# A change to a kernel

A Trainium2 kernel in raw Bass. Each change is traced through the code before it is run; then its result is given, and at the end why.

## The inputs

From the reference program:

~~~python
D_MODEL = 1024
BATCH = 1
SEQ = 256
DEPTH = 1
CHUNK = 64
Q_BLOCK = 128
POOL_WINDOWS = (2, 4, 8, 16)
N_POOL_GROUPS = len(POOL_WINDOWS)
POOL_WIDTH = D_MODEL // 2
POOL_GROUP = POOL_WIDTH // N_POOL_GROUPS
N_HEADS = 4
HEAD_DIM = D_MODEL // 16
V_HEAD_DIM = 2 * HEAD_DIM
QK_WIDTH = N_HEADS * 2 * HEAD_DIM
ATTN_WIDTH = N_HEADS * V_HEAD_DIM
ROT_DIM = HEAD_DIM // 4
ROPE_THETA = 500000.0
N_BRANCHES = 2
IN_WIDTH = POOL_WIDTH + 2 * QK_WIDTH + ATTN_WIDTH + N_BRANCHES * D_MODEL
N_EXPERTS = 32
TOP_K = 4
D_EXPERT = D_MODEL
SWIGLU_LIMIT = 7.0
SWIGLU_ALPHA = 1.702
NORM_EPS = 1e-6
kernel_name = "hybrid_pool_diffattn_moe_block"
_drawn_inputs = setup_inputs
def setup_inputs(seed: int = 0) -> dict:
    key = jax.random.key(seed)
    ks = jax.random.split(key, 26)
    f32 = jnp.float32
    nrm = lambda k, shape, sc: jax.random.normal(k, shape, f32) * sc
    L, D, E, F = DEPTH, D_MODEL, N_EXPERTS, D_EXPERT
    return {
        "x": nrm(ks[0], (BATCH, SEQ, D), 1.0),
        "mix_norm_g": 1.0 + nrm(ks[1], (L, D), 0.05),
        "w_in": nrm(ks[2], (L, D, IN_WIDTH), D ** -0.5),
        "b_branch_gate": nrm(ks[3], (L, N_BRANCHES * D), 0.02),
        "pool_w": nrm(ks[4], (L, N_POOL_GROUPS, POOL_GROUP, POOL_GROUP), POOL_GROUP ** -0.5),
        "pool_scale": 1.0 + nrm(ks[5], (L, POOL_WIDTH), 0.1),
        "pool_up": nrm(ks[6], (L, POOL_WIDTH, D), POOL_WIDTH ** -0.5),
        "q_norm_g": 1.0 + nrm(ks[7], (L, HEAD_DIM), 0.05),
        "k_norm_g": 1.0 + nrm(ks[8], (L, HEAD_DIM), 0.05),
        "lambda_q1": nrm(ks[9], (L, HEAD_DIM), 0.1),
        "lambda_k1": nrm(ks[10], (L, HEAD_DIM), 0.1),
        "lambda_q2": nrm(ks[11], (L, HEAD_DIM), 0.1),
        "lambda_k2": nrm(ks[12], (L, HEAD_DIM), 0.1),
        "subln_g": 1.0 + nrm(ks[13], (L, V_HEAD_DIM), 0.05),
        "attn_up": nrm(ks[14], (L, ATTN_WIDTH, D), ATTN_WIDTH ** -0.5),
        "w_out": nrm(ks[15], (L, D, D), D ** -0.5),
        "ffn_norm_g": 1.0 + nrm(ks[16], (L, D), 0.05),
        "router_w": nrm(ks[17], (L, D, E), D ** -0.5),
        "router_b": nrm(ks[18], (L, E), 0.01),
        "exp_w_gate": nrm(ks[19], (L, E, D, F), D ** -0.5),
        "exp_b_gate": nrm(ks[20], (L, E, F), 0.02),
        "exp_w_up": nrm(ks[21], (L, E, D, F), D ** -0.5),
        "exp_b_up": nrm(ks[22], (L, E, F), 0.02),
        "exp_w_down": nrm(ks[23], (L, E, F, D), F ** -0.5),
        "exp_b_down": nrm(ks[24], (L, E, D), 0.02),
    }
def setup_inputs(seed=0):
    import zlib
    import numpy as np
    out = dict(_drawn_inputs(seed))
    spreads = {}
    factors = {'b_branch_gate': 3.16,
     'lambda_k1': 5.419,
     'exp_b_gate': 7.054,
     'exp_b_up': 8.0,
     'exp_b_down': 6.691}
    for name, (base, spread) in spreads.items():
        noise = np.random.default_rng([zlib.crc32(name.encode()), seed]).standard_normal(out[name].shape)
        drawn = base * np.exp(spread * noise) if base else spread * noise
        out[name] = __import__('jax').numpy.asarray(drawn.astype(out[name].dtype))
    for name, factor in factors.items():
        out[name] = (out[name] * factor).astype(out[name].dtype)
    return out
~~~

## The kernel

This version passes the check below. Parts that the changes do not touch are left out, as marked.

~~~python
from contextlib import ExitStack
import numpy as np
import concourse.bass as bass
from concourse import mybir
ALU = mybir.AluOpType
ACT = mybir.ActivationFunctionType
AX = mybir.AxisListType
F32 = mybir.dt.float32
F32R = mybir.dt.float32r
BF16 = mybir.dt.bfloat16
I32 = mybir.dt.int32
P = 128
D = 1024
S = 256
NT = S // P
NC = D // P
HEADS, HD, VD = 4, 64, 128
# ... lines 18 to 23 left out
E = 32
# ... lines 25 to 27 left out
LIMIT, ALPHA = 7.0, 1.702
# ... lines 29 to 31 left out
HALF = 512
SLOTS = 8
PIECE = NC * HALF
BLOCK = 64
ROUNDS = S // BLOCK
UNROLL = 5
STEPS = E // UNROLL
PIECES_PER_EXPERT = 6
MATRICES = 3
HOLDS = 5
HOLD = 2 * PIECE
ARENA = HOLD + 10896
C_IDENT, C_TRI, C_ONES, C_IOTA, C_INV, C_COS, C_SIN, C_MINUS, C_WIDTH = 0, 128, 256, 384, 448, 512, 528, 544, 545
R_MIXG, R_BGATE, R_PSCALE, R_SUBLN, R_FFNG, R_ROWS = 0, 32, 48, 52, 53, 61
def shape_constants():
# ... lines 47 to 50 left out
    c[:, C_IOTA:C_IOTA + BLOCK] = np.arange(BLOCK)
# ... lines 52 to 55 left out
    ang = np.arange(S, dtype=np.float32)[:, None] * inv[None, :]
# ... lines 57 to 60 left out
def build(nc, A, consts, out):
    with ExitStack() as ctx:
        def sb(name, shape, dt=F32):
            return ctx.enter_context(nc.sbuf_tensor(name, shape, dt))
        def sem(name):
            return ctx.enter_context(nc.semaphore(name))
        ps = ctx.enter_context(nc.psum_tensor("ps", [P, 8, HALF], F32))
# ... lines 68 to 77 left out
        ident = con[:, C_IDENT:C_IDENT + P]
        ones_f = con[:, C_ONES:C_ONES + P]
        iota = con[:, C_IOTA:C_IOTA + BLOCK]
        taken = [0]
        def part(n):
            at = taken[0]
            taken[0] += n
            assert taken[0] <= ARENA, taken[0]
            return arena[:, at:at + n]
        def rounded(at, n):
            return arena_r[:, at:at + n]
# ... lines 89 to 93 left out
        uT = part(NG * (S + PAD)).rearrange("p (g s) -> p g s", g=NG)
        places["p"] = taken[0]
        pT = part(NG * S).rearrange("p (g s) -> p g s", g=NG)
        sums = part(2 * (S + PAD)).rearrange("p (b s) -> p b s", b=2)
        prob = part(2 * 2 * S).rearrange("p (b m s) -> p b m s", b=2, m=2)
        diff = part(2 * S).rearrange("p (b s) -> p b s", b=2)
        diffT = part(2 * S).rearrange("p (b s) -> p b s", b=2)
# ... lines 101 to 113 left out
        hT = part(NC * S).rearrange("p (c s) -> p c s", c=NC)
        places["q"] = taken[0]
        qT = part(HEADS * S).rearrange("p (h s) -> p h s", h=HEADS)
        places["k"] = taken[0]
        kT = part(HEADS * S).rearrange("p (h s) -> p h s", h=HEADS)
        places["gate"] = taken[0]
        gate = part(2 * NC * S).rearrange("p (c s) -> p c s", c=2 * NC)
# ... lines 121 to 126 left out
        part_logit = part(S)
        of_expert = part(2 * E).rearrange("p (h e) -> p h e", h=2)
        def pair(hi, lo, chunks):
            return tuple(rounded(a, chunks * S).rearrange("p (c s) -> p c s", c=chunks) for a in (hi, lo))
        o_split = pair(places["q"], places["k"], HEADS)
        y_split = pair(places["u"], places["p"], NG)
        m_split = pair(places["gate"], places["gate"] + NC * S, NC)
        h_normed = gate[:, 0:NC, :]
        filler = rounded(places["gate"], P + HALF)
        junk = gate[:, NC:, :].rearrange("p (t c) s -> p t (c s)", t=NT)
        taken[0] = places["hT"]
        bias_raw = part(3 * HALF).rearrange("p (k n) -> p k n", k=3)
        bias_rows = rounded(places["hT"], 3 * HALF).rearrange("p (k n) -> p k n", k=3)
        bias_first = rounded(places["q"], 3 * HALF).rearrange("p (k n) -> p k n", k=3)
        h_in_flat = part(HALF)
        h_in = h_in_flat.rearrange("p (c h s) -> p c h s", c=4, h=2)
        junk2 = h_in_flat
        assert taken[0] == places["q"]
        x2T = part(NC * S).rearrange("p (c s) -> p c s", c=NC)
        taken[0] = places["q"]
        h_got = part(HALF)
        act_flat = part(HALF)
        actT = part(NC * BLOCK).rearrange("p (c h s) -> p c h s", c=4, h=2)
        y_e = part(HALF)
# ... lines 151 to 156 stand in the diff
        pickw = part(NT * 2 * BLOCK).rearrange("p (t h s) -> p t h s", t=NT, h=2)
        places["expert"] = taken[0]
        part(2 * P)
        next_e = rounded(places["expert"], P).rearrange("p (h s) -> p h s", h=2)
        this_e = rounded(places["expert"] + P, P).rearrange("p (h s) -> p h s", h=2)
        rank_tab = part(NT * ROUNDS * E).rearrange("p (t n) -> p t n", t=NT)
        comb_tab = part(NT * ROUNDS * E).rearrange("p (t n) -> p t n", t=NT)
        pickT = part(S)
        assert taken[0] <= places["x"]
        taken[0] = places["x"]
        g1 = part(HALF)
        sig = part(HALF)
        gs = part(HALF)
        u1 = part(HALF)
# ... lines 171 to 208 left out
        rows = [(R_MIXG, A["mix_norm_g"].rearrange("l (c p) -> (l c) p", p=P)),
                (R_BGATE, A["b_branch_gate"].rearrange("l (c p) -> (l c) p", p=P)),
                (R_PSCALE, A["pool_scale"].rearrange("l (c p) -> (l c) p", p=P)),
                (R_SUBLN, A["subln_g"]),
                (R_FFNG, A["ffn_norm_g"].rearrange("l (c p) -> (l c) p", p=P))]
        PARAMS = len(params)
# ... lines 215 to 223 stand in the diff
        x_in = [sem(f"x_in{t}") for t in range(NT)]
        x_again = sem("x_again")
        con_in = sem("con_in")
        rows_in = sem("rows_in")
        mix_in = sem("mix_in")
        q_in = [sem(f"q_in{q}") for q in range(3)]
# ... lines 230 to 302 left out
        pick_ready = sem("pick_ready")
        first_pick = sem("first_pick")
        gathered = sem("gathered")
        h_in_ready = sem("h_in_ready")
        g_ready = sem("g_ready")
        sig_ready = sem("sig_ready")
        act_ready = sem("act_ready")
        pick_T = sem("pick_T")
        pickT_ready = sem("pickT_ready")
        expert_step = sem("expert_step")
        hg_ready = sem("hg_ready")
        h_turned = sem("h_turned")
        act_T = sem("act_T")
        actT_ready = sem("actT_ready")
        y_ready = sem("y_ready")
# ... lines 318 to 320 left out
        scattered = sem("scattered")
# ... lines 322 to 328 left out
        def cut(w, half):
            return w[:, :, HALF * half:HALF * (half + 1)]
# ... lines 331 to 357 left out
        def hold(k):
            if k == 0:
                return hold_front.rearrange("p (h x) -> p h x", h=2)
            return ring[:, 2 * (k - 1):2 * k, :]
        def hold_chunks(k):
            return hold(k).rearrange("p h (c n) -> p h c n", c=4)
# ... lines 364 to 377 stand in the diff
            return ap[:, PIECE // PARTS * q:PIECE // PARTS * (q + 1)]
        units = [(t, h) for t in range(NT) for h in range(HEADS)]
        STEPS_ATT = len(units) + 2
        strips = ([("qkv", i) for i in range(6)] + [("u", g) for g in range(NG)]
                  + [("gate", c) for c in range(NC - 1)] + [("group", i) for i in range(2)] + [("gate", NC - 1)]
                  + [("pup", c) for c in range(NC)] + [("gate", NC + c) for c in range(NC)]
# ... lines 384 to 395 left out
                    GA_P + 1: ("gate", 7), PUP_P: ("pup", NC - 1), GB_P: ("gate", 11), GB_P + 1: ("gate", 15),
                    AUP_P: ("aup", NC - 1)}
            if n in last:
                strip_wait(eng, last[n])
            else:
                eng.wait_ge(wo_done, wo_count(1, n - WO_P))
# ... lines 402 to 408 stand in the diff
                    first_half, both_halves = 2 * (n - HOLDS) + 1, 2 * (n - HOLDS) + 2
                    sp.wait_ge(piece_done, of_round + (first_half if halved(n) else both_halves))
                elif not isinstance(r, int):
                    sp.wait_ge(piece_done, r * (E * PIECES_PER_EXPERT))
                elif n == 0:
# ... lines 414 to 423 stand in the diff
                    return
                by_half = "e (h p c) n -> p e h c n" if m == 2 else "e (p h c) n -> p e h c n"
                src = A[name][0].rearrange(by_half, p=P, h=2)[:, bass.ds(expert, 1)].rearrange("p e h c n -> p h (e c n)")
# ... lines 427 to 436 stand in the diff
                    load_matrix(r, 0, n)
                with sp.Fori(1, STEPS) as step:
                    for n in range(PASS):
                        load_matrix(r, step * UNROLL, n)
                for n in range(PASS * STEPS, MATRICES * E):
                    load_matrix(r, 0, n)
            sp.dma_start(xt[:, 0, :], A["x"][0, 0:P, :]).then_inc(x_in[0], 16)
            r0, src = rows[0]
            sp.dma_start(prow[r0:r0 + src.shape[0], :], src).then_inc(mix_in, 16)
            sp.dma_start(xt[:, 1, :], A["x"][0, P:S, :]).then_inc(x_in[1], 16)
# ... lines 447 to 449 left out
            for n, src in enumerate(front):
# ... lines 451 to 457 left out
                sp.dma_start(front_slot(n, wide=src.shape[1] == 4), src).then_inc(slot_in[n % LAND], 16)
                if n == PUP_P + LAND:
                    for k, name in enumerate(("exp_b_gate", "exp_b_up", "exp_b_down")):
                        for row in range(4):
                            half = row // 2
                            sp.dma_start(bias_raw[E * row:E * (row + 1), k, :],
                                         A[name][0][:, HALF * half:HALF * (half + 1)]).then_inc(bias_in, 16)
# ... lines 465 to 468 left out
            for n in range(HOLDS):
# ... lines 470 to 472 left out
            rounds = sp.value_load(rounds_i[0:1, 0:1], min_val=1, max_val=ROUNDS)
            with sp.If(rounds > 1):
                with sp.Fori(1, rounds) as r:
                    for n in range(HOLDS):
                        load_matrix(r, 0, n)
                    load_round(r)
            for i, (t, half) in enumerate(((0, 0), (0, 1), (1, 1))):
                part_cols = slice(HALF * half, HALF * (half + 1))
# ... lines 481 to 487 left out
        def _(pe):
            mm, tr = nc.tensor.matmul, nc.tensor.transpose
# ... lines 490 to 495 left out
            def mm3(dst, a, b, start, stop):
                mm(dst, a[0], b[1], start=start, stop=False)
                mm(dst, a[1], b[0], start=False, stop=False)
                return mm(dst, a[0], b[0], start=False, stop=stop)
            def both(ops, *at):
                return tuple(ap[at] for ap in ops)
# ... lines 502 to 506 left out
            for _ in range(8):
                mm(ps[:, 7, :], filler[:, 0:P], filler[:, P:P + HALF], start=True, stop=True)
            pe.wait_ge(con_in, 16)
            pe.wait_ge(mix_in, 16)
            tr(ps[:, 6, 0:NC], prow[0:NC, :], ident[0:NC, 0:NC]).then_inc(cols_T, 1)
            for t in range(NT):
                pe.wait_ge(x_in[t], 16)
                for q in range(2):
                    for c in range(4):
                        last = tr(ps[:, 2 + 2 * t + q, P * c:P * (c + 1)],
                                  xt[:, t, P * (4 * q + c):P * (4 * q + c + 1)], ident)
                    last.then_inc(h_T, 1)
            def spread_norm():
                pe.wait_ge(rows_in, 16 * 4)
                tr(ps[:, 1, R_BGATE:R_ROWS], prow[R_BGATE:R_ROWS, :],
                   ident[R_BGATE:R_ROWS, R_BGATE:R_ROWS]).then_inc(cols_T, 1)
                pe.wait_ge(diag_ready, NT)
                for k in range(NT):
                    last = mm(ps[:, 7, P * k:P * (k + 1)], ones_f, diag[:, k, :], start=True, stop=True)
# ... lines 526 to 531 left out
            for i, piece in enumerate((Q_P, K_P, V_P)):
                for t in range(NT):
# ... lines 534 to 538 left out
                    elif piece == K_P and t == 0:
                        pe.wait_ge(h_hi, 4)
                        pe.wait_ge(h_lo, 4)
                    for c in range(NC):
                        if piece == Q_P:
# ... lines 544 to 549 left out
                            last = mm(strip_bank(s), hT[:, c, tokens], front_slot(piece)[:, c, :],
# ... lines 551 to 557 left out
            for w in range(2):
                pe.wait_ge(qk_ready, NT * (w + 1))
                for t in range(NT):
                    for h in range(HEADS):
                        last = tr(ps[:, 4 + 2 * w + t, P * h:P * (h + 1)], qk_tok[:, w, t, P * h:P * (h + 1)], ident)
# ... lines 563 to 590 left out
            for step in range(STEPS_ATT):
                if step < len(units):
# ... lines 593 to 600 left out
                    for m in range(2):
                        b = 4 + 2 * (step % 2) + m
                        rows = slice(HD * m, HD * (m + 1))
                        mm(ps[:, b, 0:keys], qT[rows, h, P * t:P * (t + 1)], kT[rows, h, 0:keys],
                           start=True, stop=True)
                    for m in range(2):
                        b = 4 + 2 * (step % 2) + m
                        last = mm(ps[:, b, keys - CHUNK:keys], mask_q[:], mask_k[:],
                                  start=False, stop=True, skip_group_check=True)
# ... lines 610 to 613 left out
                if 1 <= step <= len(units):
# ... lines 615 to 618 left out
                    for kc in range(t + 1):
                        last = tr(ps[:, 2, P * kc:P * (kc + 1)], diff[:, (step - 1) % 2, P * kc:P * (kc + 1)], ident)
                    last.then_inc(diff_T, 1)
                if step >= 2:
# ... lines 623 to 629 left out
                    for kc in range(t + 1):
                        last = mm(ps[:, 3, VD * h:VD * (h + 1)], diffT[:, step % 2, P * kc:P * (kc + 1)],
                                  vtok[:, kc, VD * h:VD * (h + 1)], start=(kc == 0), stop=(kc == t))
                    last.then_inc(o_done, 1)
            def up(kind, piece, src):
                for m in range(NC):
                    strip_start((kind, m))
                    for k in range(4):
                        if m == 0:
                            split_wait(piece, k)
                        last = mm3(strip_bank((kind, m))[:, 0:S],
                                   both(split_slot(piece, wide=True), ALL, k, slice(P * m, P * (m + 1))),
                                   both(src, ALL, k), start=(k == 0), stop=(k == 3))
# ... lines 643 to 649 left out
            for t in range(NT):
                pe.wait_ge(o_normed, t + 1)
                for h in range(HEADS):
                    last = tr(ps[:, 2 + t, P * h:P * (h + 1)], otok[:, t, VD * h:VD * (h + 1)], ident)
# ... lines 654 to 659 left out
            def early_logits():
                pe.wait_ge(rw_ready, 1)
                pe.wait_ge(x2T_even, 2)
                for c in range(4):
                    last = mm(ps[E * c:E * (c + 1), 4, 0:S], rw[:, c, :], x2T[:, c, :], start=True, stop=True)
# ... lines 665 to 677 left out
            def turn_half(t, q):
                pe.wait_ge(x2_ready, wo_count(t, q))
                for c in range(4):
                    last = tr(ps[:, 2 * t + q, P * c:P * (c + 1)],
                              xt[:, t, P * (4 * q + c):P * (4 * q + c + 1)], ident)
                last.then_inc(x2_T, 1)
            def token_logits(t, q):
                for c in range(4 * q, 4 * q + 4):
                    last = mm(ps[:, 5 + t, 0:E], x2T[:, c, P * t:P * (t + 1)], rw[:, c, :],
                              start=False, stop=(c == NC - 1))
                return last
            def keep_clock(n, bank):
                pe.wait_ge(bias_ready, 1)
                for _ in range(n):
                    mm(ps[:, bank, :], bias_rows[:, 0, 0:P], bias_rows[:, 1, :], start=True, stop=True)
            def start_from_residual(t, half):
                mm(ps[:, 2 * t + half, :], ident, xt[:, t, HALF * half:HALF * (half + 1)], start=True, stop=True)
# ... lines 695 to 702 left out
            for t in range(NT):
                mm(ps[:, 5 + t, 0:E], part_logit[:, P * t:P * (t + 1)], four_rows, start=True, stop=False)
# ... lines 705 to 715 left out
            mm(ps[:, 5, 0:E], tri, chosen[:, 0, :], start=True, stop=True)
            mm(ps[:, 5, E:2 * E], ones, chosen[:, 0, :], start=True, stop=False)
            mm(ps[:, 5, E:2 * E], tri, chosen[:, 1, :], start=False, stop=True).then_inc(rank_done, 1)
            for t in range(NT):
                last = mm(ps[0:1, 7, 0:E], ones[:, 0:1], chosen[:, t, :], start=(t == 0), stop=(t == NT - 1))
# ... lines 721 to 723 left out
            def gather():
                for t in range(NT):
                    for half in range(2):
                        last = mm(ps[BLOCK * half:BLOCK * (half + 1), 6, :], pick[:, t, :],
                                  h2[:, t, HALF * half:HALF * (half + 1)], start=(t == 0), stop=(t == NT - 1))
                last.then_inc(gathered, 1)
            def turn(bank, src):
# ... lines 731 to 809 stand in the diff
            start_from_residual(1, 1)
            pe.wait_ge(pick_ready, 1)
            pe.wait_ge(hg_ready, 1)
            turn(6, h_got).then_inc(h_turned, 1)
            pe.wait_ge(rounds_ready, 1)
            rounds = pe.value_load(rounds_i[0:1, 0:1], min_val=1, max_val=ROUNDS)
# ... lines 816 to 829 stand in the diff
            act.dma_start(con[:], consts).then_inc(con_in, 16)
            for r0, src in rows[1:]:
                act.dma_start(prow[r0:r0 + src.shape[0], :], src).then_inc(rows_in, 16)
            act.dma_start(gain[:], A["ffn_norm_g"].rearrange("l (p h c) -> p (l h) c", h=2, p=P)).then_inc(gain_in, 16)
            act.wait_ge(zero_col, 1)
            fn(scrap[:, 1:2], scrap[:, 0:1], ACT.Sqrt)
            for t in range(NT):
                act.wait_ge(x_in[t], 16)
                fn(junk[:, t, :], xt[:, t, :], ACT.Square, accum_out=ss[:, t:t + 1]).then_inc(x_sq, 1)
                act.wait_ge(x_var, t + 1)
                fn(rstd[:, t:t + 1], var[:, t:t + 1], ACT.Sqrt).then_inc(x_std, 1)
            def hi_part(n, q):
# ... lines 842 to 847 left out
                nc.scalar.copy(quarter(hi, q), quarter(ring[:, seat[n % LAND], :], q)).then_inc(w_hi, 1)
# ... lines 849 to 851 left out
            for t in range(NT):
                for q in range(2):
                    act.wait_ge(normed_T, 2 * t + q + 1)
                    place = (slice(None), slice(4 * q, 4 * q + 4), slice(P * t, P * (t + 1)))
                    nc.scalar.copy(h_split[0][place], h_normed[place]).then_inc(h_hi, 1)
            hi_parts(K_P)
            for i in range(4):
                w, t = divmod(i, NT)
# ... lines 860 to 865 left out
                nc.scalar.copy(qk_tok[:, w, t, :], strip_bank(s))
                if i >= 2:
                    act.wait_ge(qk_var, i - 1)
                strip_release(fn(squares[:, i % 2, :], strip_bank(s), ACT.Square), s)
                act.wait_ge(qk_var, i + 1)
                fn(qrs[:, i, :], qrs[:, i, :], ACT.Sqrt).then_inc(qk_std, 1)
            hi_parts(U_P)
            for t in range(NT):
                s = ("qkv", 4 + t)
                strip_wait(act, s)
                strip_release(nc.scalar.copy(vtok[:, t, :], strip_bank(s)), s)
# ... lines 877 to 879 left out
            fn(lam2, lam2, ACT.Exp).then_inc(lam_exp, 1)
            for t in range(NT):
                act.wait_ge(qk_T, t + 1)
                nc.scalar.copy(qT[:, :, P * t:P * (t + 1)],
                               ps[:, 4 + t, :].rearrange("p (h s) -> p h s", h=HEADS)).then_inc(q_moved, 1)
            def u_copy(g):
                s = ("u", g)
                strip_wait(act, s)
                strip_release(nc.scalar.copy(uT[:, g, PAD:], strip_bank(s)[:, 0:S]), s)
            def gate_tanh(c):
                s = ("gate", c)
                strip_wait(act, s)
                strip_release(fn(gate[:, c, :], strip_bank(s)[:, 0:S], ACT.Tanh, bias=hgate[:, c:c + 1], scale=0.5), s)
            def group_hi():
                for i in range(2):
# ... lines 895 to 898 left out
                    for g in range(2):
                        last = fn(y_split[0][:, 2 * i + g, :], strip_bank(s)[:, S * g:S * (g + 1)], ACT.Copy,
                                  scale=phalf[:, 2 * i + g:2 * i + g + 1])
# ... lines 902 to 907 left out
            def head_squares(t):
                act.wait_ge(o_done, HEADS * (t + 1))
                if t == 0:
                    nc.scalar.copy(otok[:, t, :], ps[:, 3, :])
                fn(junk[:, t, 0:HALF], ps[:, 3, :], ACT.Square).then_inc(o_ready, 1)
            for step in range(STEPS_ATT):
                b = step % 2
                if step < len(units):
# ... lines 916 to 918 left out
                    for m in range(2):
                        fn(prob[:, b, m, 0:keys], ps[:, 4 + 2 * b + m, 0:keys], ACT.Exp, bias=mx[:, b, m:m + 1],
# ... lines 921 to 924 left out
                if 1 <= step <= len(units):
                    t, h = units[step - 1]
                    act.wait_ge(diff_T, step)
                    nc.scalar.copy(diffT[:, (step - 1) % 2, 0:P * (t + 1)], ps[:, 2, 0:P * (t + 1)]).then_inc(diffT_ready, 1)
# ... lines 929 to 935 left out
            fn(ors, ors, ACT.Sqrt).then_inc(o_std, 1)
# ... lines 937 to 940 left out
            for t in range(NT):
                act.wait_ge(o_T, t + 1)
                fn(o_split[0][:, :, P * t:P * (t + 1)], ps[:, 2 + t, :].rearrange("p (h s) -> p h s", h=HEADS), ACT.Copy,
                   scale=subln8).then_inc(o_hi, 1)
# ... lines 945 to 948 left out
            for m in range(NC):
                act.wait_ge(merged, m + 1)
                nc.scalar.copy(m_split[0][:, m, :], gate[:, NC + m, :]).then_inc(m_hi, 1)
            act.wait_ge(bias_in, 16 * 12)
            nc.scalar.copy(bias_first, bias_raw).then_inc(bias_hi, 1)
            def squares2(t, half):
# ... lines 955 to 957 left out
                fn(junk2, xt[:, t, HALF * half:HALF * (half + 1)], ACT.Square,
                   accum_out=ss2[:, t, half:half + 1]).then_inc(x2_sq, 1)
            def root2(t):
                act.wait_ge(x2_var, t + 1)
                act.wait_ge(x2_sq, wo_count(t, 1))
                fn(rstd[:, t:t + 1], ss2[:, t, 1:2], ACT.Sqrt, scale=1.0 / D, bias=ss[:, t:t + 1]).then_inc(x2_std, 1)
            def normed(t):
                for half in range(2):
                    fn(h2[:, t, HALF * half:HALF * (half + 1)].rearrange("q (c p) -> q p c", c=4),
                       xt[:, t, :].rearrange("q (p h c) -> q p h c", h=2, c=4)[:, :, half, :], ACT.Copy,
                       scale=rstd[:, t:t + 1]).then_inc(h2_ready, 1)
# ... lines 969 to 973 left out
            nc.scalar.copy(part_logit, ps[:, 4, 0:S]).then_inc(part_moved, 1)
            act.wait_ge(x2_T, 3)
            nc.scalar.copy(x2T[:, 4:8, 0:P], ps[:, 1, :].rearrange("p (c s) -> p c s", c=4)).then_inc(x2T_odd, 1)
# ... lines 977 to 982 left out
            for t in range(NT):
                fn(expo[:, t, :], logit[:, t, :], ACT.Exp, bias=negtop[:, t:t + 1]).then_inc(top_exp, 1)
            act.wait_ge(gathered, 1)
            nc.scalar.copy(h_got, ps[:, 6, :]).then_inc(hg_ready, 1)
            act.wait_ge(rounds_ready, 1)
            rounds = act.value_load(rounds_i[0:1, 0:1], min_val=1, max_val=ROUNDS)
# ... lines 989 to 1017 stand in the diff
                    act.wait_ge(gathered, r * E + 1)
                    nc.scalar.copy(h_got, ps[:, 6, :]).then_inc(hg_ready, 1)
                    experts(r)
            for t in range(NT):
                act.wait_ge(scattered, 2 * t + 1)
                nc.scalar.copy(y_out[:, t, 0:HALF], ps[:, 2 * t, :]).then_inc(act_out_ready, 1)
            act.wait_ge(act_out_ready, NT)
            act.dma_start(out[0, P:S, 0:HALF], y_out[:, 1, 0:HALF]).then_inc(out_done, 16)
        @block.gpsimd
        def _(pool):
# ... lines 1028 to 1043 left out
            for g in range(NG):
                strip_read(pool, ("u", g))
                cur = uT[:, g, :]
                for k in range(g + 1):
                    lo, shift = (2 << k) - 1, 1 << k
                    nxt = sums[:, k % 2, :]
                    own(gp.tensor_tensor(nxt[:, lo:], cur[:, lo:], cur[:, lo - shift:S + PAD - shift], ALU.add))
# ... lines 1051 to 1060 left out
            gp.memset(y_e, 0.0).then_inc(y_ready, 1)
            pool.wait_ge(y_ready, 1)
            gp.memset(pickT, 0.0).then_inc(pickT_ready, 1)
        @block.vector
        def _(dve):
# ... lines 1066 to 1089 left out
            for t in range(NT):
                v.tensor_scalar(diag[:, t, :], ident, rstd[:, t:t + 1], None, ALU.mult).then_inc(diag_ready, 1)
# ... lines 1092 to 1125 left out
            for i in range(4):
                w, t = divmod(i, NT)
# ... lines 1128 to 1202 left out
            for m in range(NC):
# ... lines 1204 to 1206 left out
                strip_release(v.scalar_tensor_tensor(out=gate[:, m, :], in0=gate[:, m, :], scalar=1.0,
                                                     in1=strip_bank(s)[:, 0:S], op0=ALU.add, op1=ALU.mult), s)
# ... lines 1209 to 1221 left out
            for m in range(NC):
# ... lines 1223 to 1225 left out
                strip_release(v.scalar_tensor_tensor(out=gate[:, NC + m, :], in0=gate[:, NC + m, :], scalar=1.0,
                                                     in1=strip_bank(s)[:, 0:S], op0=ALU.add, op1=ALU.mult), s)
# ... lines 1228 to 1231 left out
            v.scalar_tensor_tensor(out=bias_rows, in0=bias_first.bitcast(F32), scalar=con[:, C_MINUS:C_MINUS + 1],
                                   in1=bias_raw, op0=ALU.mult, op1=ALU.add).then_inc(bias_ready, 1)
            by_row = ident.rearrange("p (h q e) -> p h q e", h=2, q=2)
            v.tensor_reduce(four_rows, ident.rearrange("p (g e) -> p e g", g=4), AX.X, ALU.add)
# ... lines 1236 to 1238 left out
            def residual(t, half):
                dve.wait_ge(wo_done, wo_count(t, half))
                z = xt[:, t, HALF * half:HALF * (half + 1)]
# ... lines 1242 to 1252 left out
            def normed(t):
                for half in range(2):
                    v.tensor_scalar(h2[:, t, HALF * half:HALF * (half + 1)].rearrange("q (c p) -> q p c", c=4),
# ... lines 1256 to 1265 left out
            v.tensor_copy(x2T[:, 4:8, P:S], ps[:, 3, :].rearrange("p (c s) -> p c s", c=4)).then_inc(x2T_last, 1)
# ... lines 1267 to 1285 left out
            def rank_block(r):
                return v.tensor_scalar(rank_tab[:, :, E * r:E * (r + 1)], ranks, -1.0 - BLOCK * r, None, ALU.add)
            own(rank_block(0))
            def select(n):
                for t in range(NT):
                    last = v.tensor_scalar(pick[:, t, :], iota, rank_tab[:, t, bass.ds(n, 1)], None, ALU.is_equal)
                return last
            def weigh(n):
                for t in range(NT):
                    v.tensor_scalar(pickw[:, t], wide(iota, [P, 2, BLOCK], 1), rank_tab[:, t, bass.ds(n, 1)],
                                    comb_tab[:, t, bass.ds(n, 1)], ALU.is_equal, ALU.mult)
            def name_expert(tile, n):
                return v.tensor_copy(tile, of_expert[:, :, bass.ds(n, 1)].broadcast_to([P, 2, BLOCK]))
            select(0).then_inc(first_pick, 1)
            name_expert(next_e, 0).then_inc(pick_ready, 1)
# ... lines 1301 to 1305 left out
            own(v.tensor_scalar(cnt2[:, 0:1], cnt, float(BLOCK), 1.0, ALU.is_gt, ALU.add))
            own(v.scalar_tensor_tensor(out=cnt2[:, 1:2], in0=cnt, scalar=2.0 * BLOCK, in1=cnt2[:, 0:1],
                                       op0=ALU.is_gt, op1=ALU.add))
            v.scalar_tensor_tensor(out=rounds_i[:], in0=cnt, scalar=3.0 * BLOCK, in1=cnt2[:, 1:2],
# ... lines 1310 to 1317 left out
            def gathered_in():
                v.tensor_tensor(h_in, ps[:, 6, :].rearrange("p (c h s) -> p c h s", c=4, h=2),
                                wide(gain[:].rearrange("p h c -> p c h"), [P, 4, 2, BLOCK], 3),
                                ALU.mult).then_inc(h_in_ready, 1)
            dve.wait_ge(gain_in, 16)
            dve.wait_ge(h_turned, 1)
            gathered_in()
            dve.wait_ge(rounds_ready, 1)
            rounds = dve.value_load(rounds_i[0:1, 0:1], min_val=1, max_val=ROUNDS)
# ... lines 1327 to 1361 stand in the diff
                    gathered_in()
                    experts(r)
            for t in range(NT):
                dve.wait_ge(scattered, 2 * t + 2)
                v.tensor_copy(y_out[:, t, HALF:D], ps[:, 2 * t + 1, :]).then_inc(dve_out_ready, 1)
_INS = ["x", "mix_norm_g", "w_in", "b_branch_gate", "pool_w", "pool_scale", "pool_up", "q_norm_g", "k_norm_g",
        "lambda_q1", "lambda_k1", "lambda_q2", "lambda_k2", "subln_g", "attn_up", "w_out", "ffn_norm_g",
        "router_w", "router_b", "exp_w_gate", "exp_b_gate", "exp_w_up", "exp_b_up", "exp_w_down", "exp_b_down"]
def kernel(**inputs):
# ... lines 1371 to 1380 left out
    out = nc.dram_tensor("out", (1, S, D), F32, kind="ExternalOutput").ap()
# ... lines 1382 to 1384 left out
~~~

## The check

Each version is built for the chip and then run in the instruction-level simulator with its race detector on. The run must end, and the outputs must be finite and agree with the reference within bounds. A version can fail by a data race, a semaphore race, a deadlock, NaN or inf, wrong values, a read of memory that it has not written, or a refusal by the build. The simulator fills memory that was never written with NaN and refuses most reads of bytes that still belong to an earlier tile. The race detector takes semaphore waits and drains, with what follows from them, as order. Queue order serves between TensorE's matmuls and transposes, except in the row-tile case below; on another engine it does not order a compute instruction's write after an earlier compute instruction's read, whatever the distance. It also counts as data races, when nothing orders them, two engines on one PSUM bank and 32-partition quadrant, reads included; two matmuls from different row tiles of one tiling mode into one bank and quadrant; and two Pool instructions in which different Q7 cores both read or both write the same 16 partitions, the cores being counted from each operand's start partition. A wait on an engine's compute instruction covers its earlier compute instructions. Most reads of SBUF or PSUM bytes last written under another tensor's name are refused, padding included.

## Change 1, to the kernel above

~~~diff
--- before.py
+++ after.py
@@ -151,6 +151,9 @@
         left, expo, logit, combf, ranks = [act_flat[:, NT * E * i:NT * E * (i + 1)].rearrange("p (t e) -> p t e", t=NT)
                                            for i in range(5)]
         act_out = act_flat
+        last_y = act_flat
+        last_actT = h_got.rearrange("p (c h s) -> p c h s", c=4, h=2)
+        last_pickT = part_logit
         assert taken[0] == places["gate"]
         h2 = part(NT * D).rearrange("p (t d) -> p t d", t=NT)
         pick = part(NT * BLOCK).rearrange("p (t s) -> p t s", t=NT)
@@ -215,9 +218,10 @@
         slot_in = [sem(f"slot_in{i}") for i in range(SLOTS)]
         matrix_in = [sem(f"matrix_in{k}") for k in range(HOLDS)]
         lower_in = [sem(f"lower_in{k}") for k in range(HOLDS)]
-        tail_gate = [sem(f"tail_gate{i}") for i in range(2)]
-        tail_up = [sem(f"tail_up{i}") for i in range(3)]
-        tail_down = [sem(f"tail_down{i}") for i in range(2)]
+        tail_before = [sem(f"tail_before{i}") for i in range(2)]
+        tail_last = [sem(f"tail_last{i}") for i in range(3)]
+        y_rest = sem("y_rest")
+        y_cleared = sem("y_cleared")
         bias_read = sem("bias_read")
         piece_done = sem("piece_done")
         zero_col = sem("zero_col")
@@ -364,14 +368,20 @@
         def landings(k):
             return MATRICES * E // HOLDS + (1 if k < MATRICES * E % HOLDS else 0)
         PASS = MATRICES * UNROLL
+        PAIR = MATRICES * (E - 2)
+        GATE30, UP30, GATE31, UP31, DOWN30, DOWN31 = range(PAIR, PAIR + 6)
+        TAIL = {DOWN30: ((0, 2), (2, 4)), DOWN31: ((0, 2), (2, 3), (3, 4))}
         def halved(n):
-            return n % MATRICES == 2 or n % PASS == 6
+            return matrix(n)[1] == 2 or n < PAIR and n % PASS == 6
         def lowers(k, end):
-            return len([n for n in range(k, end, HOLDS) if halved(n) and n < MATRICES * (E - 1)])
+            return len([n for n in range(k, end, HOLDS) if halved(n) and n not in TAIL])
+        def matrix(n):
+            if n < PAIR:
+                return divmod(n, MATRICES)
+            return ((E - 2, 0), (E - 2, 1), (E - 1, 0), (E - 1, 1), (E - 2, 2), (E - 1, 2))[n - PAIR]
         h_split = tuple(ring_r[seat[H_SLOT]][:, NC * S * i:NC * S * (i + 1)].rearrange("p (c s) -> p c s", c=NC)
                         for i in range(2))
         PARTS = 4
-        TAIL_PARTS = (((0, 2), (2, 4)), ((0, 2), (2, 3), (3, 4)), ((0, 2), (2, 4)))
         def lo_count(n, q):
             return PARTS * SPLIT.index(n) + q + 1
         def quarter(ap, q):
@@ -402,7 +412,8 @@
         @block.sync
         def _(sp):
             def load_matrix(r, base, n):
-                k, m = n % HOLDS, n % MATRICES
+                k = n % HOLDS
+                in_pass, m = matrix(n)
                 of_round = r * (E * PIECES_PER_EXPERT) + base * PIECES_PER_EXPERT
                 at_start = isinstance(base, int) and n < HOLDS
                 if not at_start:
@@ -414,10 +425,9 @@
                     sp.wait_ge(o_T, NT)
                 else:
                     front_piece_free(sp, LEFT_BY[n])
-                expert = base + n // MATRICES
-                last = n // MATRICES == E - 1
+                expert = base + in_pass
                 name = ("exp_w_gate", "exp_w_up", "exp_w_down")[m]
-                if not halved(n) and not last:
+                if not halved(n):
                     src = A[name][0].rearrange("e (p r) n -> p e (r n)", p=P)[:, bass.ds(expert, 1), :]
                     sp.dma_start(hold(k).rearrange("p h x -> p (h x)"),
                                  src.rearrange("p e x -> p (e x)")).then_inc(matrix_in[k], 16)
@@ -427,10 +437,10 @@
                 sp.dma_start(hold(k)[:, 0, :], src[:, 0, :]).then_inc(matrix_in[k], 16)
                 if halved(n) and not at_start:
                     sp.wait_ge(piece_done, of_round + both_halves)
-                if not last:
+                if n not in TAIL:
                     sp.dma_start(hold(k)[:, 1, :], src[:, 1, :]).then_inc(lower_in[k], 16)
                     return
-                for signal, (c0, c1) in zip((tail_gate, tail_up, tail_down)[m], TAIL_PARTS[m]):
+                for signal, (c0, c1) in zip(tail_before if n == DOWN30 else tail_last, TAIL[n]):
                     sp.dma_start(hold(k)[:, 1, D * c0:D * c1], src[:, 1, D * c0:D * c1]).then_inc(signal, 16)
             def load_round(r):
                 for n in range(HOLDS, PASS):
@@ -731,79 +741,90 @@
                 for c in range(4):
                     last = tr(ps[:, bank, P * c:P * (c + 1)], src[:, P * c:P * (c + 1)], ident)
                 return last
-            def scatter(signal=None):
+            def scatter(y, weights, signal=None):
                 for t in range(NT):
                     for half in range(2):
                         rows = slice(BLOCK * half, BLOCK * (half + 1))
-                        last = mm(ps[:, 2 * t + half, :], pickT[rows, P * t:P * (t + 1)], y_e[rows, :],
+                        last = mm(ps[:, 2 * t + half, :], weights[rows, P * t:P * (t + 1)], y[rows, :],
                                   start=False, stop=True, skip_group_check=True)
                         if signal:
                             last.then_inc(signal, 1)
-            def expert(r, step, j):
-                base = step * UNROLL
-                done = r * E + base
-                final = j == E - 1
-                def product(k, bank, src):
-                    n = MATRICES * j + k // 2
-                    at = n % HOLDS
-                    m = k // 2
-                    if k % 2 == 0:
+            def product(r, step, n, bank, src):
+                at = n % HOLDS
+                for half in range(2):
+                    if half == 0:
                         pe.wait_ge(matrix_in[at], r * (16 * landings(at)) + step * (16 * PASS // HOLDS)
                                    + 16 * (n // HOLDS + 1))
-                    elif halved(n) and not final:
+                    elif halved(n) and n not in TAIL:
                         pe.wait_ge(lower_in[at], r * (16 * lowers(at, MATRICES * E)) + step * (16 * lowers(at, PASS))
                                    + 16 * lowers(at, n + 1))
                     for c in range(4):
-                        if final and k % 2 == 1:
-                            for landed, (c0, _c1) in zip((tail_gate, tail_up, tail_down)[m], TAIL_PARTS[m]):
+                        if half == 1 and n in TAIL:
+                            for landed, (c0, _c1) in zip(tail_before if n == DOWN30 else tail_last, TAIL[n]):
                                 if c == c0:
                                     pe.wait_ge(landed, r * 16 + 16)
-                        for half in range(2):
-                            last = mm(ps[BLOCK * half:BLOCK * (half + 1), bank, :], src[:, c, k % 2, :],
-                                      hold_chunks(at)[:, k % 2, c, HALF * half:HALF * (half + 1)],
-                                      start=False, stop=(k % 2 == 1 and c == 3), skip_group_check=True)
+                        for to in range(2):
+                            last = mm(ps[BLOCK * to:BLOCK * (to + 1), bank, :], src[:, c, half, :],
+                                      hold_chunks(at)[:, half, c, HALF * to:HALF * (to + 1)],
+                                      start=False, stop=(half == 1 and c == 3), skip_group_check=True)
                     last.then_inc(piece_done, 1)
-                def biases(k, bank):
-                    named = this_e if k == 2 else next_e
-                    mm(ps[:, bank, :], named.rearrange("p h s -> p (h s)"), bias_rows[:, k, :],
-                       start=True, stop=False, skip_group_check=True)
-                def turn_weights(bank):
-                    for t in range(NT):
-                        last = tr(ps[:, bank, P * t:P * (t + 1)], pickw[:, t].rearrange("p h s -> p (h s)"), ident)
-                    last.then_inc(pick_T, 1)
-                pe.wait_ge(h_in_ready, done + (j + 1))
-                biases(0, 4)
-                product(0, 4, h_in)
-                product(1, 4, h_in)
-                pe.wait_ge(y_ready, done + (j + 1))
-                pe.wait_ge(pickT_ready, done + (j + 1))
-                scatter()
-                biases(1, 5)
-                product(2, 5, h_in)
-                product(3, 5, h_in)
-                if final:
-                    pe.wait_ge(expert_step, done * 2 + (2 * j + 1))
-                    turn_weights(6)
-                    pe.wait_ge(act_ready, done + (j + 1))
-                    turn(7, act_out).then_inc(act_T, 1)
-                else:
-                    pe.wait_ge(pick_ready, done + (j + 2))
-                    gather()
-                    pe.wait_ge(act_ready, done + (j + 1))
-                    turn(7, act_out).then_inc(act_T, 1)
-                    turn_weights(5)
-                    pe.wait_ge(hg_ready, done + (j + 2))
-                    turn(6, h_got).then_inc(h_turned, 1)
-                pe.wait_ge(actT_ready, done + (j + 1))
-                biases(2, 7)
-                product(4, 7, actT)
-                product(5, 7, actT)
+            def biases(k, bank, named):
+                mm(ps[:, bank, :], named.rearrange("p h s -> p (h s)"), bias_rows[:, k, :],
+                   start=True, stop=False, skip_group_check=True)
+            def turn_weights(bank):
+                for t in range(NT):
+                    last = tr(ps[:, bank, P * t:P * (t + 1)], pickw[:, t].rearrange("p h s -> p (h s)"), ident)
+                last.then_inc(pick_T, 1)
+            def gate_and_up(r, step, n, i):
+                pe.wait_ge(h_in_ready, i + 1)
+                biases(0, 4, next_e)
+                product(r, step, n, 4, h_in)
+                pe.wait_ge(y_ready, i + 1)
+                pe.wait_ge(pickT_ready, i + 1)
+                scatter(y_e, pickT)
+                biases(1, 5, next_e)
+                product(r, step, n + 1, 5, h_in)
+            def turns(i):
+                pe.wait_ge(pick_ready, i + 2)
+                gather()
+                pe.wait_ge(act_ready, i + 1)
+                turn(7, act_out).then_inc(act_T, 1)
+                turn_weights(5)
+                pe.wait_ge(hg_ready, i + 2)
+                turn(6, h_got).then_inc(h_turned, 1)
+            def expert(r, step, j):
+                i = r * E + step * UNROLL + j
+                gate_and_up(r, step, MATRICES * j, i)
+                turns(i)
+                pe.wait_ge(actT_ready, i + 1)
+                biases(2, 7, this_e)
+                product(r, step, MATRICES * j + 2, 7, actT)
+            def last_pair(r):
+                i = r * E + E - 2
+                gate_and_up(r, 0, GATE30, i)
+                turns(i)
+                pe.wait_ge(h_in_ready, i + 2)
+                biases(0, 4, next_e)
+                product(r, 0, GATE31, 4, h_in)
+                pe.wait_ge(pickT_ready, i + 2)
+                biases(1, 5, next_e)
+                product(r, 0, UP31, 5, h_in)
+                pe.wait_ge(actT_ready, i + 1)
+                biases(2, 7, this_e)
+                pe.wait_ge(act_ready, i + 2)
+                turn(6, act_out).then_inc(act_T, 1)
+                turn_weights(5)
+                product(r, 0, DOWN30, 7, actT)
+                biases(2, 4, next_e)
+                pe.wait_ge(y_ready, i + 2)
+                scatter(y_e, pickT)
+                pe.wait_ge(actT_ready, i + 2)
+                product(r, 0, DOWN31, 4, last_actT)
             def experts(r):
                 with pe.Fori(0, STEPS) as step:
                     for j in range(UNROLL):
                         expert(r, step, j)
-                for j in range(UNROLL * STEPS, E):
-                    expert(r, 0, j)
+                last_pair(r)
             pe.wait_ge(first_pick, 1)
             pe.wait_ge(h2_ready, 2 * NT)
             gather()
@@ -816,14 +837,20 @@
             experts(0)
             with pe.If(rounds > 1):
                 with pe.Fori(1, rounds) as r:
+                    pe.wait_ge(pickT_ready, r * E + 1)
+                    pe.wait_ge(y_ready, r * E + 1)
+                    pe.wait_ge(y_rest, r)
+                    scatter(last_y, last_pickT)
                     pe.wait_ge(pick_ready, r * E + 1)
                     gather()
                     pe.wait_ge(hg_ready, r * E + 1)
                     turn(6, h_got).then_inc(h_turned, 1)
+                    pe.wait_ge(y_cleared, r)
                     experts(r)
             pe.wait_ge(pickT_ready, rounds * E + 1)
             pe.wait_ge(y_ready, rounds * E + 1)
-            scatter(signal=scattered)
+            pe.wait_ge(y_rest, rounds)
+            scatter(last_y, last_pickT, signal=scattered)
         @block.scalar
         def _(act):
             fn = nc.scalar.activation
@@ -989,29 +1016,42 @@
             def expert(r, step, j):
                 base = step * UNROLL
                 done = r * E + base
-                final = j == E - 1
-                def pick_weights(bank):
-                    act.wait_ge(pick_T, done + (j + 1))
-                    nc.scalar.copy(pickT, ps[:, bank, 0:S]).then_inc(pickT_ready, 1)
                 act.wait_ge(g_ready, done + (j + 1))
                 fn(sig, g1, ACT.Sigmoid, scale=ALPHA).then_inc(sig_ready, 1)
-                if final:
-                    pick_weights(6)
-                else:
-                    act.wait_ge(gathered, done + (j + 2))
-                    nc.scalar.copy(h_got, ps[:, 6, :]).then_inc(hg_ready, 1)
+                act.wait_ge(gathered, done + (j + 2))
+                nc.scalar.copy(h_got, ps[:, 6, :]).then_inc(hg_ready, 1)
                 act.wait_ge(act_T, done + (j + 1))
                 nc.scalar.copy(actT.rearrange("p c h s -> p (c h s)"), ps[:, 7, :]).then_inc(actT_ready, 1)
-                if not final:
-                    pick_weights(5)
+                act.wait_ge(pick_T, done + (j + 1))
+                nc.scalar.copy(pickT, ps[:, 5, 0:S]).then_inc(pickT_ready, 1)
                 act.wait_ge(piece_done, done * PIECES_PER_EXPERT + (PIECES_PER_EXPERT * j + 6))
                 nc.scalar.copy(y_e, ps[:, 7, :]).then_inc(y_ready, 1)
+            def last_pair(r):
+                i = r * E + E - 2
+                pieces = r * (E * PIECES_PER_EXPERT)
+                act.wait_ge(g_ready, i + 1)
+                fn(sig, g1, ACT.Sigmoid, scale=ALPHA).then_inc(sig_ready, 1)
+                act.wait_ge(gathered, i + 2)
+                nc.scalar.copy(h_got, ps[:, 6, :]).then_inc(hg_ready, 1)
+                act.wait_ge(act_T, i + 1)
+                nc.scalar.copy(actT.rearrange("p c h s -> p (c h s)"), ps[:, 7, :]).then_inc(actT_ready, 1)
+                act.wait_ge(pick_T, i + 1)
+                nc.scalar.copy(pickT, ps[:, 5, 0:S]).then_inc(pickT_ready, 1)
+                act.wait_ge(g_ready, i + 2)
+                fn(sig, g1, ACT.Sigmoid, scale=ALPHA).then_inc(sig_ready, 1)
+                act.wait_ge(act_T, i + 2)
+                nc.scalar.copy(last_actT.rearrange("p c h s -> p (c h s)"), ps[:, 6, :]).then_inc(actT_ready, 1)
+                act.wait_ge(pick_T, i + 2)
+                nc.scalar.copy(last_pickT, ps[:, 5, 0:S]).then_inc(pickT_ready, 1)
+                act.wait_ge(piece_done, pieces + 2 * (DOWN30 + 1))
+                nc.scalar.copy(y_e, ps[:, 7, :]).then_inc(y_ready, 1)
+                act.wait_ge(piece_done, pieces + 2 * (DOWN31 + 1))
+                nc.scalar.copy(last_y[:, 0:S], ps[:, 4, 0:S]).then_inc(y_ready, 1)
             def experts(r):
                 with act.Fori(0, STEPS) as step:
                     for j in range(UNROLL):
                         expert(r, step, j)
-                for j in range(UNROLL * STEPS, E):
-                    expert(r, 0, j)
+                last_pair(r)
             experts(0)
             with act.If(rounds > 1):
                 with act.Fori(1, rounds) as r:
@@ -1327,35 +1367,58 @@
             def expert(r, step, j):
                 base = step * UNROLL
                 done = r * E + base
-                final = j == E - 1
                 dve.wait_ge(piece_done, done * PIECES_PER_EXPERT + (PIECES_PER_EXPERT * j + 2))
                 v.tensor_scalar(g1, ps[:, 4, :], LIMIT, None, ALU.min).then_inc(g_ready, 1)
                 weigh(done + j)
                 name_expert(this_e, base + j)
-                if not final:
-                    select(done + (j + 1)).then_inc(pick_ready, 1)
+                select(done + (j + 1)).then_inc(pick_ready, 1)
                 dve.wait_ge(sig_ready, done + (j + 1))
                 v.tensor_tensor(gs, g1, sig, ALU.mult).then_inc(expert_step, 1)
                 dve.wait_ge(piece_done, done * PIECES_PER_EXPERT + (PIECES_PER_EXPERT * j + 4))
+                swiglu(done * 2 + (2 * j + 2))
+                name_expert(next_e, base + (j + 1))
+                dve.wait_ge(h_turned, done + (j + 2))
+                gathered_in()
+            def swiglu(steps_done):
                 v.tensor_scalar(u1, ps[:, 5, :], LIMIT, -LIMIT, ALU.min, ALU.max).then_inc(expert_step, 1)
-                dve.wait_ge(expert_step, done * 2 + (2 * j + 2))
+                dve.wait_ge(expert_step, steps_done)
                 v.scalar_tensor_tensor(out=act_out.rearrange("q (c p) -> q p c", c=4),
                                        in0=u1.rearrange("q (p c) -> q p c", c=4), scalar=1.0,
                                        in1=gs.rearrange("q (p c) -> q p c", c=4), op0=ALU.add,
                                        op1=ALU.mult).then_inc(act_ready, 1)
-                if not final:
-                    name_expert(next_e, base + (j + 1))
-                    dve.wait_ge(h_turned, done + (j + 2))
-                    gathered_in()
+            def last_pair(r):
+                i = r * E + E - 2
+                pieces = r * (E * PIECES_PER_EXPERT)
+                dve.wait_ge(piece_done, pieces + 2 * (GATE30 + 1))
+                v.tensor_scalar(g1, ps[:, 4, :], LIMIT, None, ALU.min).then_inc(g_ready, 1)
+                weigh(i)
+                name_expert(this_e, E - 2)
+                select(i + 1).then_inc(pick_ready, 1)
+                dve.wait_ge(sig_ready, i + 1)
+                v.tensor_tensor(gs, g1, sig, ALU.mult).then_inc(expert_step, 1)
+                dve.wait_ge(piece_done, pieces + 2 * (UP30 + 1))
+                swiglu(i * 2 + 2)
+                name_expert(next_e, E - 1)
+                dve.wait_ge(h_turned, i + 2)
+                gathered_in()
+                dve.wait_ge(piece_done, pieces + 2 * (GATE31 + 1))
+                v.tensor_scalar(g1, ps[:, 4, :], LIMIT, None, ALU.min).then_inc(g_ready, 1)
+                weigh(i + 1)
+                dve.wait_ge(sig_ready, i + 2)
+                v.tensor_tensor(gs, g1, sig, ALU.mult).then_inc(expert_step, 1)
+                dve.wait_ge(piece_done, pieces + 2 * (UP31 + 1))
+                swiglu(i * 2 + 4)
+                dve.wait_ge(piece_done, pieces + 2 * (DOWN31 + 1))
+                v.tensor_copy(last_y[:, S:], ps[:, 4, S:HALF]).then_inc(y_rest, 1)
             def experts(r):
                 with dve.Fori(0, STEPS) as step:
                     for j in range(UNROLL):
                         expert(r, step, j)
-                for j in range(UNROLL * STEPS, E):
-                    expert(r, 0, j)
+                last_pair(r)
             experts(0)
             with dve.If(rounds > 1):
                 with dve.Fori(1, rounds) as r:
+                    v.memset(y_e, 0.0).then_inc(y_cleared, 1)
                     select(r * E).then_inc(pick_ready, 1)
                     name_expert(next_e, 0)
                     dve.wait_ge(h_turned, r * E + 1)
~~~

### Trace

1. Hunks in order.
- Aliases: `last_y = act_flat`, `last_actT` over `h_got`, `last_pickT = part_logit`.
- Semaphores: `tail_before` (2), `tail_last` (3), `y_rest`, `y_cleared` replace the three tail lists.
- Numbering: `PAIR` = 90; GATE30, UP30, GATE31, UP31, DOWN30, DOWN31 = 90..95; `halved`, `lowers`, `matrix`, `TAIL`.
- Sync loader: `in_pass, m = matrix(n)`, and tail loads only for n in `TAIL`.
- TensorE: `scatter(y, weights)`, free-standing helpers, `last_pair`, and a start-of-round scatter.
- ScalarE: `last_pair`, banks 5, 6, 7 and 4 into `pickT`, `last_actT`, `last_pickT`, `y_e`, `last_y[:, 0:S]`.
- VectorE: `swiglu`, `last_pair`, `last_y[:, S:]` from bank 4, and a memset of `y_e` per later round.

2. Are the loads still counted correctly? The loop covers n = 0..14 for six steps, experts 0..29, and the tail covers 90..95. Holds n % 5 are 0, 1, 2, 3, 4, 0. `matrix_in[0]` gets loads 0, 5, ..., 95, which is 20 = `landings(0)`, and the others get 19. For n = 90 TensorE waits for 16 * 19, exactly the 19th landing. For n = 95 it waits for 16 * 20. These agree.

3. Lower halves: n = 90..93 are not halved, since `n < PAIR and ...` is false and m is 0 or 1. One DMA then fills the hold. 94 and 95 are halved and in `TAIL`, so `lowers` excludes them on both sides. DOWN30 uses two pieces on `tail_before` and DOWN31 uses three on `tail_last`, each awaited at its c0. Sizes are 2048 columns, or 1024, of a 4096-column half. The counts close.

4. Hold reuse: load 95 waits for `piece_done` 2 * 90 + 1 = 181 and then 182, the two pieces of GATE30 in hold 0. TensorE issues products 90, 91, 92, 93, 94, 95, so `piece_done` follows n. Both source layouts give row p * 8 + h * 4 + c for gate and up, while down always takes the `(h p c)` layout. The expert index is 30 or 31.

5. Does the pair deadlock? Take r = 0, i = 30.
- Expert 29 leaves `h_in_ready` 31, `pickT_ready` 31, `y_ready` 31, `pick_ready` 31.
- GATE30 waits for 31. VectorE sees 182 and raises `g_ready` to 31 and `pick_ready` to 32. UP30 reaches 184, and `swiglu(62)` makes `act_ready` 31.
- TensorE gathers (32) and turns `act_out` into bank 7 and the weights into bank 5. ScalarE gives `hg_ready` 32, then `actT_ready` 31 and `pickT_ready` 32. TensorE turns `h_got`, and VectorE makes `h_in_ready` 32.
- GATE31 runs, then UP31 after `pickT_ready` 32. `act_ready` becomes 32, and the turn into bank 6 and the weights into bank 5 follow.
- DOWN30 reaches 190 and ScalarE raises `y_ready` to 32. The scatter runs, `actT_ready` is 32, and DOWN31 reaches 192.

Every wait has its increment, so nothing hangs.

6. Buffer reuse inside the pair.
- Bank 4 for GATE31: `act_ready` 31 covers the VectorE read into `g1`. For DOWN31, `act_ready` 32 covers the second read.
- Bank 5: `act_ready` covers `u1`, and `pickT_ready` 32 covers the ScalarE copy before `biases(1, 5, next_e)`.
- Bank 6: `h_in_ready` 32 precedes the turn of `act_out`.
- `this_e` stays 30 for DOWN30; `next_e` is 31, written before `h_in_ready` 32, and is read by three bias matmuls.
- `last_actT` over `h_got`: the copy waits for `act_T` 32, after TensorE's turn of `h_got`.
- `pickT` and `y_e` of expert 29 are scattered before `pick_T` 31 and piece 190 respectively.

`part_logit` belongs to the same arena and is written in full by ScalarE before its new read. Part of the surrounding layout is left out, so its neighbours cannot be checked further.

7. VectorE against itself: the second `g1` and `gs` writes follow reads for expert 30. Those reads are covered by `act_ready` 31, TensorE waits for that before GATE31, and VectorE waits for GATE31's `piece_done` 186. That chain orders them. `swiglu(64)` waits for both of expert 31's `expert_step` increments.

8. The end of the pair. ScalarE runs `act.wait_ge(piece_done, pieces + 2 * (DOWN31 + 1))`, value 192, then `nc.scalar.copy(last_y[:, 0:S], ps[:, 4, 0:S])`. VectorE runs the same wait for 192, then `v.tensor_copy(last_y[:, S:], ps[:, 4, S:HALF])`. The SBUF halves are disjoint: columns 0..255 and 256..511. Are the PSUM reads ordered? Both cover partitions 0..127 of bank 4, all four quadrants. `ps` is [P, 8, HALF] in fp32, so columns 0..255 and 256..511 lie in one 2 KiB bank.

9. Search for an order between those reads. Before its copy ScalarE waits for `piece_done` 190 and then 192, neither raised by VectorE. ScalarE's increment is `y_ready`, which VectorE never awaits here. VectorE's is `y_rest`, awaited only by TensorE in `pe.wait_ge(y_rest, rounds)` or the per-round form. The last common event is TensorE's 192nd piece, and both engines leave from it. The Trainium skill's page on PSUM says two engines on one bank and quadrant collide, ScalarE read against VectorE read at disjoint columns included. No line serialises the two copies.

10. Does this path always run? `experts(0)` is unconditional on both engines and ends in `last_pair(0)`, so round 0 meets it whatever `rounds` holds. In the old code ScalarE alone copied the expert output out of bank 7.

11. Later places, briefly. After round 0 `pickT_ready` and `y_ready` are 33 and `y_rest` is 1, matching `rounds * E + 1` and `rounds`. For r >= 1 the counts r * E + 1 match too. `y_cleared` orders the memset of `y_e` before TensorE's next scatter from it. The memset follows VectorE's wait for 192, which TensorE reached after its `y_e` scatter, and that scatter had waited for ScalarE's write. These close.

12. Weighing: load numbering, hold reuse, semaphore counts and the aliases hold together, and no deadlock or stale value appears. The one fault is the pair of bank 4 reads by ScalarE and VectorE after the same `piece_done` value, unordered on every schedule. The forecast is a data race report, as a PSUM bank conflict, at the end of the first round's last pair.

Verdict before the run: it fails with a data race (chance of passing: 4 in 100).

### Result

The version failed with a data race.

~~~text
PsumBankConflict: PSUM bank conflict (core 0): Activation READ(ps) and the earlier DVE READ(ps) both use PSUM bank 4, partitions 0-31, and nothing orders them: the earlier instruction is DVE instruction #581 and engine Activation is only synchronized with DVE instructions through #580.
Prior Instruction I-4531 : DVE TensorCopy wait:S[piece_done]>=192 out=[dt.float32@arena_set+11008:[[19088, 128], [1, 256]]] in=[dt.float32@ps_set+2304:[[4096, 128], [1, 256]]]  update:S[y_rest]++1
Current Instruction I-3520 : ACT TensorCopy wait:S[piece_done]>=192 out=[dt.float32@arena_set+10752:[[19088, 128], [1, 256]]] in=[dt.float32@ps_set+2048:[[4096, 128], [1, 256]]]  update:S[y_ready]++1
~~~

## Trying a fix

Steps 8 and 9 found this: the message's ScalarE read at ps_set+2048 and VectorE read at ps_set+2304 are bank 4's column halves, both released by `piece_done` 192. Splitting by partitions gives each engine its own quadrants, keeping both copies concurrent, unlike a wait between them.

~~~diff
--- before.py
+++ after.py
@@ -1047,5 +1047,5 @@
                 nc.scalar.copy(y_e, ps[:, 7, :]).then_inc(y_ready, 1)
                 act.wait_ge(piece_done, pieces + 2 * (DOWN31 + 1))
-                nc.scalar.copy(last_y[:, 0:S], ps[:, 4, 0:S]).then_inc(y_ready, 1)
+                nc.scalar.copy(last_y[0:BLOCK, :], ps[0:BLOCK, 4, :]).then_inc(y_ready, 1)
             def experts(r):
                 with act.Fori(0, STEPS) as step:
@@ -1410,5 +1410,5 @@
                 swiglu(i * 2 + 4)
                 dve.wait_ge(piece_done, pieces + 2 * (DOWN31 + 1))
-                v.tensor_copy(last_y[:, S:], ps[:, 4, S:HALF]).then_inc(y_rest, 1)
+                v.tensor_copy(last_y[BLOCK:P, :], ps[BLOCK:P, 4, :]).then_inc(y_rest, 1)
             def experts(r):
                 with dve.Fori(0, STEPS) as step:
~~~

ScalarE takes partitions 0..63 and VectorE 64..127, so the bank 4 reads share no quadrant and the writes to `last_y` are disjoint. Together they cover all 512 columns of all 128 partitions. TensorE still awaits both `y_ready` and `y_rest` before each scatter from `last_y`, and no count changes. The remaining risk is a second fault hidden behind the first, most likely in the later-round path or around `part_logit`, whose neighbours are left out; the printed orders hold, so a pass is expected. Chance of passing: 88 in 100.

The patched version passed the check.

The pass confirms that disjoint quadrants remove the reported conflict; it was not run on a chip. The patch cures the fault and adds no wait. Two copies are still released together, and `last_y` is still filled by both. It gives up the split by columns: each engine now copies 512 columns of 64 partitions instead of 256 columns of 128. The printed code shows no second place to mend.

## Why change 1 failed

The deciding rule is in the Trainium skill's PSUM page: two engines may not use one bank and 32-partition quadrant at once, reads included, even at disjoint columns. Before the change ScalarE alone copied each expert's output out of bank 7 into `y_e`, so no second reader shared that bank with it.

A chip can be harmed as well: both reads are released by the same count, and for reads that overlap in time the page gives `PSUM_COLLISION`, status 1004 and mostly wrong data. This kernel on a chip: not run.

The trace in hindsight. The forecast was right. Step 8 decided it, by placing both column ranges in one 2 KiB bank, and step 9 by finding no wait between the readers. Step 6 left the neighbours of `part_logit` open because their layout is left out. The patched version keeps that alias, the numbering and the `last_pair` order, so its pass settles those doubts for the simulator and the inputs tested. The trace named no second fault, and the run of the patched version showed none.

To carry over. When a change splits the copy out of a PSUM tile between ScalarE and VectorE, check the bank and quadrant of both reads, not the columns. Any two engines that access PSUM, reading or writing, need an order between them or different banks or quadrants; waiting for the same semaphore value gives no such order.
